# PSUM bank used for the transposed expert weights that feed the down-projection bias matmuls, on the PE and Activation sides

A Trainium2 kernel in raw Bass, reviewed for correctness before it was run.

## The reference

~~~python
import jax, jax.numpy as jnp
from jax import lax
import numpy as np
D_MODEL = 1024
BATCH = 1
SEQ = 256
DEPTH = 1
HEAD_DIM = 64
N_NSA_HEADS = 8
N_NSA_KV = 2
NSA_REP = N_NSA_HEADS // N_NSA_KV
N_FOX_HEADS = 4
N_SB_HEADS = 4
D_NSA = N_NSA_HEADS * HEAD_DIM
D_FOX = N_FOX_HEADS * HEAD_DIM
D_SB = N_SB_HEADS * HEAD_DIM
D_MIX = D_NSA + D_FOX + D_SB
N_NSA_BRANCH = 3
CMP_LEN = 32
CMP_STRIDE = 16
CMP_HIDDEN = 128
SEL_LEN = 64
SEL_TOPK = 16
WINDOW = 512
Q_BLOCK = 128
N_EXPERTS = 32
TOP_K = 4
D_EXPERT = D_MODEL
SWIGLU_LIMIT = 7.0
SWIGLU_ALPHA = 1.702
MOE_BLOCK = 256
DEEPNORM_ALPHA = (2 * DEPTH) ** 0.25
DEEPNORM_BETA = (8 * DEPTH) ** -0.25
LN_EPS = 1e-5
RMS_EPS = 1e-6
NEG_INF = -1e30
FORGET_BIAS_INIT = 3.0
COL_NSA_Q = D_NSA
COL_NSA_KV = N_NSA_BRANCH * 2 * N_NSA_KV * HEAD_DIM
COL_NSA_GATE = N_NSA_BRANCH * N_NSA_HEADS
COL_FOX_QKV = 3 * D_FOX
COL_FOX_F = N_FOX_HEADS
COL_SB_QKV = 3 * D_SB
OFF_NSA_KV = COL_NSA_Q
OFF_NSA_GATE = OFF_NSA_KV + COL_NSA_KV
OFF_FOX_QKV = OFF_NSA_GATE + COL_NSA_GATE
OFF_FOX_F = OFF_FOX_QKV + COL_FOX_QKV
OFF_SB_QKV = OFF_FOX_F + COL_FOX_F
D_IN = OFF_SB_QKV + COL_SB_QKV
kernel_name = "hybrid_nsa_fox_stickbreak_moe_deepnorm"
F32 = jnp.float32
def layer_norm(x, g, b):
    xf = x.astype(F32)
    mu = jnp.mean(xf, axis=-1, keepdims=True)
    var = jnp.mean(jnp.square(xf - mu), axis=-1, keepdims=True)
    return ((xf - mu) * lax.rsqrt(var + LN_EPS) * g + b).astype(x.dtype)
def rms_norm(x, g):
    xf = x.astype(F32)
    return xf * lax.rsqrt(jnp.mean(jnp.square(xf), axis=-1, keepdims=True) + RMS_EPS) * g
def masked_softmax(s, mask):
    s = jnp.where(mask, s.astype(F32), NEG_INF)
    p = jax.nn.softmax(s, axis=-1)
    return p * jnp.any(mask, axis=-1, keepdims=True)
def alibi_slopes(n):
    return jnp.exp2(-8.0 * jnp.arange(1, n + 1, dtype=F32) / n)
def blocks_to_seq(o):
    nqb, b, h, qb, d = o.shape
    return o.transpose(1, 0, 3, 2, 4).reshape(b, nqb * qb, h * d)
def nsa_attention(q, k_br, v_br, gates, pos_k, pos_v, w1_k, w2_k, w1_v, w2_v):
    B, H, S, dh = q.shape
    G, R = N_NSA_KV, NSA_REP
    scale = dh ** -0.5
    kc, ks, kw = k_br[0], k_br[1], k_br[2]
    vc, vs, vw = v_br[0], v_br[1], v_br[2]
    n_cmp = (S - CMP_LEN) // CMP_STRIDE + 1
    cmp_idx = jnp.arange(n_cmp)[:, None] * CMP_STRIDE + jnp.arange(CMP_LEN)[None, :]
    cmp_end = cmp_idx[:, -1]
    def compress(kv, pos, w1, w2):
        blk = kv[:, :, cmp_idx] + pos
        hid = jax.nn.gelu(blk.reshape(B, G, n_cmp, CMP_LEN * dh) @ w1)
        return hid @ w2
    k_cmp = compress(kc, pos_k, w1_k, w2_k)
    v_cmp = compress(vc, pos_v, w1_v, w2_v)
    n_blk = S // SEL_LEN
    n_sel = min(SEL_TOPK, n_blk)
    overlap = jax.nn.one_hot(cmp_idx // SEL_LEN, n_blk, dtype=F32).mean(axis=1)
    ks_blk = ks.reshape(B, G, n_blk, SEL_LEN, dh)
    vs_blk = vs.reshape(B, G, n_blk, SEL_LEN, dh)
    kw_pad = jnp.pad(kw, ((0, 0), (0, 0), (WINDOW, 0), (0, 0)))
    vw_pad = jnp.pad(vw, ((0, 0), (0, 0), (WINDOW, 0), (0, 0)))
    slopes = alibi_slopes(H).reshape(1, G, R, 1, 1)
    b_ix = jnp.arange(B)[:, None, None, None]
    g_ix = jnp.arange(G)[None, :, None, None]
    blk_ids = jnp.arange(n_blk)
    sel_off = jnp.arange(SEL_LEN)
    win_off = jnp.arange(Q_BLOCK + WINDOW)
    def block(i):
        q0 = i * Q_BLOCK
        t = q0 + jnp.arange(Q_BLOCK)
        tf = t.astype(F32)
        qb = lax.dynamic_slice_in_dim(q, q0, Q_BLOCK, axis=2).reshape(B, G, R, Q_BLOCK, dh)
        gb = lax.dynamic_slice_in_dim(gates, q0, Q_BLOCK, axis=2).reshape(B, G, R, Q_BLOCK, N_NSA_BRANCH)
        s_c = jnp.einsum('bgrqd,bgnd->bgrqn', qb, k_cmp).astype(F32) * scale \
            - slopes * (tf[:, None] - cmp_end[None, :].astype(F32))
        p_c = masked_softmax(s_c, cmp_end[None, :] <= t[:, None])
        o_c = jnp.einsum('bgrqn,bgnd->bgrqd', p_c, v_cmp)
        imp = jnp.einsum('bgrqn,nj->bgqj', p_c, overlap)
        cur = (t // SEL_LEN)[:, None]
        valid = blk_ids[None, :] <= cur
        forced = valid & ((blk_ids[None, :] == 0) | (blk_ids[None, :] >= cur - 1))
        imp = jnp.where(forced, jnp.inf, jnp.where(valid, imp, -jnp.inf))
        _, sel = lax.top_k(imp, n_sel)
        k_sel = ks_blk[b_ix, g_ix, sel].reshape(B, G, Q_BLOCK, n_sel * SEL_LEN, dh)
        v_sel = vs_blk[b_ix, g_ix, sel].reshape(B, G, Q_BLOCK, n_sel * SEL_LEN, dh)
        pos_sel = (sel[..., None] * SEL_LEN + sel_off).reshape(B, G, Q_BLOCK, n_sel * SEL_LEN)
        dist_sel = t[None, None, :, None] - pos_sel
        s_s = jnp.einsum('bgrqd,bgqkd->bgrqk', qb, k_sel).astype(F32) * scale \
            - slopes * dist_sel[:, :, None].astype(F32)
        p_s = masked_softmax(s_s, (dist_sel >= 0)[:, :, None])
        o_s = jnp.einsum('bgrqk,bgqkd->bgrqd', p_s, v_sel)
        k_win = lax.dynamic_slice_in_dim(kw_pad, q0, Q_BLOCK + WINDOW, axis=2)
        v_win = lax.dynamic_slice_in_dim(vw_pad, q0, Q_BLOCK + WINDOW, axis=2)
        pos_w = q0 - WINDOW + win_off
        dist_w = t[:, None] - pos_w[None, :]
        mask_w = (pos_w[None, :] >= 0) & (dist_w >= 0) & (dist_w < WINDOW)
        s_w = jnp.einsum('bgrqd,bgkd->bgrqk', qb, k_win).astype(F32) * scale \
            - slopes * dist_w.astype(F32)
        p_w = masked_softmax(s_w, mask_w)
        o_w = jnp.einsum('bgrqk,bgkd->bgrqd', p_w, v_win)
        o = gb[..., 0:1] * o_c + gb[..., 1:2] * o_s + gb[..., 2:3] * o_w
        return o.reshape(B, H, Q_BLOCK, dh)
    return blocks_to_seq(lax.map(block, jnp.arange(S // Q_BLOCK)))
def forgetting_attention(q, k, v, log_f):
    B, H, S, dh = q.shape
    scale = dh ** -0.5
    c = jnp.cumsum(log_f, axis=-1)
    key_pos = jnp.arange(S)
    def block(i):
        q0 = i * Q_BLOCK
        t = q0 + jnp.arange(Q_BLOCK)
        qb = lax.dynamic_slice_in_dim(q, q0, Q_BLOCK, axis=2)
        cb = lax.dynamic_slice_in_dim(c, q0, Q_BLOCK, axis=2)
        s = jnp.einsum('bhqd,bhkd->bhqk', qb, k).astype(F32) * scale \
            + cb[..., :, None] - c[..., None, :]
        p = masked_softmax(s, key_pos[None, :] <= t[:, None])
        return jnp.einsum('bhqk,bhkd->bhqd', p, v)
    return blocks_to_seq(lax.map(block, jnp.arange(S // Q_BLOCK)))
def stick_breaking_attention(q, k, v):
    B, H, S, dh = q.shape
    scale = dh ** -0.5
    key_pos = jnp.arange(S)
    def block(i):
        q0 = i * Q_BLOCK
        t = q0 + jnp.arange(Q_BLOCK)
        qb = lax.dynamic_slice_in_dim(q, q0, Q_BLOCK, axis=2)
        z = jnp.einsum('bhqd,bhkd->bhqk', qb, k).astype(F32) * scale
        strict = key_pos[None, :] < t[:, None]
        log_beta = jax.nn.log_sigmoid(z)
        log_keep = jnp.where(strict, jax.nn.log_sigmoid(-z), 0.0)
        shifted = jnp.concatenate([log_keep[..., 1:], jnp.zeros_like(log_keep[..., :1])], axis=-1)
        later = lax.cumsum(shifted, axis=3, reverse=True)
        a = jnp.where(strict, jnp.exp(log_beta + later), 0.0)
        return jnp.einsum('bhqk,bhkd->bhqd', a, v)
    return blocks_to_seq(lax.map(block, jnp.arange(S // Q_BLOCK)))
def hybrid_mixer(x, w_in, b_in, pos_k, pos_v, w1_k, w2_k, w1_v, w2_v, g_out, w_out):
    B, S, _ = x.shape
    proj = x @ w_in + b_in
    q_nsa = proj[..., :OFF_NSA_KV].reshape(B, S, N_NSA_HEADS, HEAD_DIM).transpose(0, 2, 1, 3)
    kv_nsa = proj[..., OFF_NSA_KV:OFF_NSA_GATE].reshape(
        B, S, N_NSA_BRANCH, 2, N_NSA_KV, HEAD_DIM).transpose(2, 3, 0, 4, 1, 5)
    gates = jax.nn.sigmoid(proj[..., OFF_NSA_GATE:OFF_FOX_QKV].reshape(
        B, S, N_NSA_BRANCH, N_NSA_HEADS)).transpose(0, 3, 1, 2)
    fox = proj[..., OFF_FOX_QKV:OFF_FOX_F].reshape(B, S, 3, N_FOX_HEADS, HEAD_DIM).transpose(2, 0, 3, 1, 4)
    log_f = jax.nn.log_sigmoid(proj[..., OFF_FOX_F:OFF_SB_QKV].astype(F32)).transpose(0, 2, 1)
    sb = proj[..., OFF_SB_QKV:].reshape(B, S, 3, N_SB_HEADS, HEAD_DIM).transpose(2, 0, 3, 1, 4)
    o_nsa = nsa_attention(q_nsa, kv_nsa[:, 0], kv_nsa[:, 1], gates, pos_k, pos_v, w1_k, w2_k, w1_v, w2_v)
    o_fox = forgetting_attention(fox[0], fox[1], fox[2], log_f)
    o_sb = stick_breaking_attention(sb[0], sb[1], sb[2])
    o = jnp.concatenate([
        rms_norm(o_nsa, g_out[:D_NSA]),
        rms_norm(o_fox, g_out[D_NSA:D_NSA + D_FOX]),
        rms_norm(o_sb, g_out[D_NSA + D_FOX:]),
    ], axis=-1).astype(x.dtype)
    return o @ w_out
def moe_ffn(h, router_w, router_b, w_gu, b_gu, w_dn, b_dn):
    B, S, D = h.shape
    T = B * S
    M = T * TOP_K
    xt = h.reshape(T, D)
    logits = (xt @ router_w + router_b).astype(F32)
    top_logit, top_e = lax.top_k(logits, TOP_K)
    top_w = jax.nn.softmax(top_logit, axis=-1)
    flat_e = top_e.reshape(M)
    flat_tok = jnp.repeat(jnp.arange(T, dtype=jnp.int32), TOP_K)
    flat_w = top_w.reshape(M)
    order = jnp.argsort(flat_e)
    sorted_e = flat_e[order]
    counts = jnp.bincount(flat_e, length=N_EXPERTS)
    start = jnp.cumsum(counts) - counts
    padded = (counts + MOE_BLOCK - 1) // MOE_BLOCK * MOE_BLOCK
    pad_end = jnp.cumsum(padded)
    pad_start = pad_end - padded
    dest = pad_start[sorted_e] + jnp.arange(M) - start[sorted_e]
    n_blocks = -(-M // MOE_BLOCK) + N_EXPERTS
    P = n_blocks * MOE_BLOCK
    buf_tok = jnp.zeros((P,), jnp.int32).at[dest].set(flat_tok[order])
    buf_w = jnp.zeros((P,), F32).at[dest].set(flat_w[order])
    blk_e = jnp.minimum(jnp.searchsorted(pad_end, jnp.arange(n_blocks) * MOE_BLOCK, side='right'),
                        N_EXPERTS - 1)
    def expert_block(args):
        e, tok, w = args
        xb = xt[tok]
        gu = xb @ w_gu[e] + b_gu[e]
        gate = jnp.minimum(gu[:, :D_EXPERT], SWIGLU_LIMIT)
        up = jnp.clip(gu[:, D_EXPERT:], -SWIGLU_LIMIT, SWIGLU_LIMIT)
        act = gate * jax.nn.sigmoid(SWIGLU_ALPHA * gate) * (up + 1.0)
        y = act @ w_dn[e] + b_dn[e]
        return (y * w[:, None]).astype(h.dtype)
    ys = lax.map(expert_block, (blk_e, buf_tok.reshape(n_blocks, MOE_BLOCK), buf_w.reshape(n_blocks, MOE_BLOCK)))
    out = jnp.zeros((T, D), h.dtype).at[buf_tok].add(ys.reshape(P, D))
    return out.reshape(B, S, D)
def setup_inputs(seed: int = 0) -> dict:
    key = jax.random.key(seed)
    ks = jax.random.split(key, 24)
    L = DEPTH
    def nrm(k, shape, scale):
        return jax.random.normal(k, shape, F32) * scale
    x = nrm(ks[0], (BATCH, SEQ, D_MODEL), 1.0)
    w_in = nrm(ks[1], (L, D_MODEL, D_IN), D_MODEL ** -0.5)
    b_in = nrm(ks[2], (L, D_IN), 0.01).at[:, OFF_FOX_F:OFF_SB_QKV].add(FORGET_BIAS_INIT)
    cmp_pos_k = nrm(ks[3], (L, CMP_LEN, HEAD_DIM), 0.1)
    cmp_pos_v = nrm(ks[4], (L, CMP_LEN, HEAD_DIM), 0.1)
    cmp_w1_k = nrm(ks[5], (L, CMP_LEN * HEAD_DIM, CMP_HIDDEN), (CMP_LEN * HEAD_DIM) ** -0.5)
    cmp_w2_k = nrm(ks[6], (L, CMP_HIDDEN, HEAD_DIM), CMP_HIDDEN ** -0.5)
    cmp_w1_v = nrm(ks[7], (L, CMP_LEN * HEAD_DIM, CMP_HIDDEN), (CMP_LEN * HEAD_DIM) ** -0.5)
    cmp_w2_v = nrm(ks[8], (L, CMP_HIDDEN, HEAD_DIM), CMP_HIDDEN ** -0.5)
    g_out = 1.0 + nrm(ks[9], (L, D_MIX), 0.02)
    w_out = nrm(ks[10], (L, D_MIX, D_MODEL), D_MIX ** -0.5 * DEEPNORM_BETA)
    ln1_g = 1.0 + nrm(ks[11], (L, D_MODEL), 0.02)
    ln1_b = nrm(ks[12], (L, D_MODEL), 0.02)
    router_w = nrm(ks[13], (L, D_MODEL, N_EXPERTS), D_MODEL ** -0.5)
    router_b = nrm(ks[14], (L, N_EXPERTS), 0.01)
    w_gate_up = nrm(ks[15], (L, N_EXPERTS, D_MODEL, 2 * D_EXPERT), D_MODEL ** -0.5)
    b_gate_up = nrm(ks[16], (L, N_EXPERTS, 2 * D_EXPERT), 0.01)
    w_down = nrm(ks[17], (L, N_EXPERTS, D_EXPERT, D_MODEL), D_EXPERT ** -0.5 * DEEPNORM_BETA)
    b_down = nrm(ks[18], (L, N_EXPERTS, D_MODEL), 0.01)
    ln2_g = 1.0 + nrm(ks[19], (L, D_MODEL), 0.02)
    ln2_b = nrm(ks[20], (L, D_MODEL), 0.02)
    return {'x': x, 'w_in': w_in, 'b_in': b_in, 'cmp_pos_k': cmp_pos_k, 'cmp_pos_v': cmp_pos_v,
            'cmp_w1_k': cmp_w1_k, 'cmp_w2_k': cmp_w2_k, 'cmp_w1_v': cmp_w1_v, 'cmp_w2_v': cmp_w2_v,
            'g_out': g_out, 'w_out': w_out, 'ln1_g': ln1_g, 'ln1_b': ln1_b,
            'router_w': router_w, 'router_b': router_b, 'w_gate_up': w_gate_up, 'b_gate_up': b_gate_up,
            'w_down': w_down, 'b_down': b_down, 'ln2_g': ln2_g, 'ln2_b': ln2_b}
def reference(x, w_in, b_in, cmp_pos_k, cmp_pos_v, cmp_w1_k, cmp_w2_k, cmp_w1_v, cmp_w2_v,
              g_out, w_out, ln1_g, ln1_b, router_w, router_b, w_gate_up, b_gate_up,
              w_down, b_down, ln2_g, ln2_b):
    for l in range(DEPTH):
        mix = hybrid_mixer(x, w_in[l], b_in[l], cmp_pos_k[l], cmp_pos_v[l], cmp_w1_k[l], cmp_w2_k[l],
                           cmp_w1_v[l], cmp_w2_v[l], g_out[l], w_out[l])
        x = layer_norm(DEEPNORM_ALPHA * x + mix, ln1_g[l], ln1_b[l])
        ffn = moe_ffn(x, router_w[l], router_b[l], w_gate_up[l], b_gate_up[l], w_down[l], b_down[l])
        x = layer_norm(DEEPNORM_ALPHA * x + ffn, ln2_g[l], ln2_b[l])
    return x
_drawn_inputs = setup_inputs
def setup_inputs(seed=0):
    import zlib
    import numpy as np
    out = dict(_drawn_inputs(seed))
    spreads = {}
    factors = {'cmp_pos_k': 5.325,
     'g_out': 3.272,
     'router_b': 3.138,
     'b_gate_up': 8.0,
     'b_down': 8.0,
     'ln2_g': 2.836,
     'ln2_b': 2.949}
    for name, (base, spread) in spreads.items():
        noise = np.random.default_rng([zlib.crc32(name.encode()), seed]).standard_normal(out[name].shape)
        drawn = base * np.exp(spread * noise) if base else spread * noise
        out[name] = __import__('jax').numpy.asarray(drawn.astype(out[name].dtype))
    for name, factor in factors.items():
        out[name] = (out[name] * factor).astype(out[name].dtype)
    return out
~~~

## The kernel before

This version failed with a data race:

~~~text
PsumBankConflict: PSUM bank conflict (core 0): Activation READ(PB7) and the earlier PE WRITE(PB7) both use PSUM bank 7, partitions 0-31, and nothing orders them: the earlier instruction is PE instruction #558 and engine Activation is only synchronized with PE instructions through #557. Two engines may not access one 2048-byte PSUM bank within the same 32-partition quadrant at the same time, reads included and whether or not their bytes overlap (here partitions 0-31 on PE and 0-127 on Activation): the bank is one single-ported RAM per partition and the hardware does not arbitrate. On trn2 the NEFF runs to completion and NRT reports TRAINIUM_NC_ERROR_TYPE_PSUM_COLLISION (NRT_EXEC_COMPLETED_WITH_ERR, code 1004), a colliding read can return corrupted data and a colliding Activation or DVE write is mostly dropped; measured for every pairing of a PE write, an Activation read or write and a DVE read or write in one block, clean across quadrants and across banks. Order the two with a semaphore wait, or put them on different banks. (neuron-cc's scheduler fences such pairs, in a pass concourse does not run; Tile serializes the accesses to each PSUM bank.)
Prior Instruction I-2011 :  PE Matmult wait:S[s_wts_ok]>=1 out=[dt.float32@PB7_set:[[512, 32], [1, 128]]] in=[dt.float32@K_set:[[1202, 128], [1, 128]], dt.float32@K_set+392:[[1202, 128], [1, 32]]] start_tensor_calc=True stop_tensor_calc=True tile_size=(128, 32) tile_position=(0, 0) 
[cut]
~~~

Parts that the change does not touch are left out, as marked.

~~~python
from contextlib import ExitStack
import concourse.bass as bass
from concourse import mybir
ALU = mybir.AluOpType
ACT = mybir.ActivationFunctionType
AX = mybir.AxisListType
F32 = mybir.dt.float32
BF16 = mybir.dt.bfloat16
U32 = mybir.dt.uint32
I32 = mybir.dt.int32
P = 128
TOKENS = 256
TB = TOKENS // P
D = 1024
KT = D // P
DH = 64
CMP_LEN, CMP_STRIDE, CMP_BLOCKS = 32, 16, 16
N_EXPERTS = 32
TOP_K = 4
PAIRS = N_EXPERTS // 2
IN_ORDER = 3
SLOTS = 64
XSLOTS = 32
MAX_EXTRA = (TOKENS - SLOTS) // XSLOTS
EXPERTS_PADDED = N_EXPERTS + 2
GU_CHUNKS = 4
DN_CHUNKS = 4
assert KT == 2 * GU_CHUNKS == 2 * DN_CHUNKS
ALPHA = 2.0 ** 0.25
SCALE = DH ** -0.5
LN_EPS, RMS_EPS = 1e-5, 1e-6
LIMIT, SWIGLU_ALPHA = 7.0, 1.702
MASKED = -1e30
NOT_ROUTED = -4096.0
N_ROWS, G_OUT_COL = 57, 49
GELU_C = 0.7978845608028654
C_Q, C_KC, C_VC, C_KS, C_VS, C_KW, C_VW, C_GATE = 0, 512, 640, 768, 896, 1024, 1152, 1280
C_FQ, C_FK, C_FV, C_FF, C_BQ, C_BK, C_BV, D_IN = 1304, 1560, 1816, 2072, 2076, 2332, 2588, 2844
V_SEL, V_WIN, V_GATE, V_FOX, V_F, V_SB, V_COLS = 0, 128, 256, 280, 536, 540, 796
W_IN_GROUPS = [(C_KC, C_KS), (C_KS, C_FQ), (0, C_KC), (C_FQ, C_FV), (C_FV, C_BQ), (C_BQ, C_BV), (C_BV, D_IN)]
def slope(head):
    return 2.0 ** (-8.0 * (head + 1) / 8)
def hybrid_layer(nc, x, w_in, b_in, pos_k, pos_v, w1_k, w2_k, w1_v, w2_v, g_out, w_out, ln1_g, ln1_b,
                 router_w, router_b, w_gu, b_gu, w_dn, b_dn, ln2_g, ln2_b, out):
    with ExitStack() as ctx:
        def sb(name, cols, dt=F32):
            return ctx.enter_context(nc.sbuf_tensor(name, [P, cols], dt))
        def sem(name):
            return ctx.enter_context(nc.semaphore(name))
        GU = KT * 2 * D
        WB = sb("WB", 2 * GU + KT * D)
# ... lines 52 to 77 left out
        X = sb("X", TB * D)
# ... lines 79 to 109 left out
        CT = take(TB * P, b=TB, t=P)
# ... lines 111 to 119 left out
        K = sb("K", 1202)
        take = carver(K[:, :])
        ident = take(P)
        iota_s = take(SLOTS)
        pidx = take(SLOTS)
        posm = take(EXPERTS_PADDED * TB, e=EXPERTS_PADDED, b=TB)
        wts = take(EXPERTS_PADDED * TB, e=EXPERTS_PADDED, b=TB)
        lg = take(TB * N_EXPERTS, b=TB, e=N_EXPERTS)
        msk = take(TB * N_EXPERTS, b=TB, e=N_EXPERTS)
        m8 = take(TB * 8, b=TB, e=8)
# ... lines 130 to 146 left out
        QUARTER = GU // GU_CHUNKS
# ... lines 148 to 160 left out
        V = take(TB * V_COLS, b=TB, c=V_COLS)
# ... lines 162 to 165 left out
        L = [take(768) for _ in range(3)]
        PT = [take(768) for _ in range(2)]
# ... lines 168 to 173 left out
        VCZ = take(512, h=8, d=DH)
# ... lines 175 to 211 left out
        PB = [ctx.enter_context(nc.psum_tensor(f"PB{i}", [P, 512], F32)) for i in range(8)]
# ... lines 213 to 215 left out
        ssq_acc zs zcp sps zmk spm incl arg aexp ssqm rms_in rms_p op ymix lnstat lnp x1ok x1t x1tsb lgt
        route ract rsum cntp routed xin ysb_ok ysb_dv clip cur cse xclip xcur wt_ps xa ohs oht ga
        xg_ok guc g_ok sig act at actT dn_used ct ct_sb comb xoh xga xxg xct xctd xgu gu xguc xdnc xgok xsig
        xact xat xactT xyd fout outd v_self a_self p_self lgp lgc foldok nx_ok wts_ok xgs xgt""".split()
# ... lines 220 to 233 left out
        NL = len(outputs) - 2
# ... lines 235 to 248 left out
        NU = len(units)
        NSA = 8
# ... lines 251 to 373 left out
        def _(pool):
            link = chain(pool, "p_self")
            sel_op = pool.affine_select
            link(pool.memset(ident, 0.0))
            sel_op(out=ident, in_=ident, compare_op=ALU.not_equal, fill=1.0, base=0, pattern=[[-1, P]],
                   channel_multiplier=1).then_inc(s["cst"], 1)
            link(pool.memset(causal, 0.0))
# ... lines 381 to 447 left out
        def _(act):
# ... lines 449 to 452 left out
            for b in (1, 3):
                act.wait_ge(s["xt_ps"], b + 1)
                act.activation(xT[:, 2 * b:2 * b + 2, :].rearrange("p k t -> p (k t)"), PB[b][:, :], ACT.Copy)\
                   .then_inc(s["xt_sb"], 1)
            act.wait_ge(s["kvp_ok"], 1)
# ... lines 458 to 490 left out
            def pta(u):
                act.wait_ge(s["pts"], 2 * u + 1)
                if u >= 2:
                    act.wait_ge(s["pv"], u - 1)
                act.activation(PT[u % 2][:, 0:384], PB[4][:, 0:384], ACT.Copy).then_inc(s["pta"], 1)
            def squares(i):
                kind, r = o_order[i]
# ... lines 498 to 504 left out
                link(act.activation(ssq[:, g, :] if first else sq, ps, ACT.Square))
                act.activation(oT[:, i, :], ps, ACT.Copy, scale=cols[:, G_OUT_COL + i:G_OUT_COL + i + 1]).then_inc(s["oscaled"], 1)
            for t in range(NSA + 3):
                if t < NSA:
                    exps(t)
                if t == 1:
                    act.wait_ge(s["pct"], 1)
                    act.activation(PcT, PB[5][:, 0:256], ACT.Copy).then_inc(s["pct_sb"], 1)
                if 2 <= t < NSA + 2:
                    pta(t - 2)
                if t >= 3 and units[t - 3][0] == "win":
                    squares(o_index[("nsa", units[t - 3][1])])
                if len(early) + t < NL:
                    evict(len(early) + t)
                if t == 6:
                    act.wait_ge(s["ev_dve"], ready["vf.1"][1])
                    link(act.activation(lt, V[:, :, V_F:V_F + 4], ACT.Abs))
                    link(act.activation(lt, lt, ACT.Exp, scale=-1.0))
                    act.activation(lt, lt, ACT.Ln, bias=1.0).then_inc(s["lf_act"], 1)
            for j in range(2):
                act.wait_ge(s["zcp"], j + 1)
                link(act.activation(sp[j], zc[j], ACT.Abs))
                link(act.activation(sp[j], sp[j], ACT.Exp, scale=-1.0))
                if j == 0:
                    exps(NSA)
            for j in range(2):
                act.activation(sp[j], sp[j], ACT.Ln, bias=1.0).then_inc(s["sps"], 1)
            exps(NSA + 1)
            pta(NSA)
            for j in range(2):
                act.wait_ge(s["arg"], j + 1)
                act.activation(zm[j], zm[j], ACT.Exp).then_inc(s["aexp"], 1)
                if j == 0:
                    squares(4)
                    pta(NSA + 1)
            for i in (5, 6, 7):
                squares(i)
            act.wait_ge(s["op"], 12)
            act.dma_start(bgu[0:N_EXPERTS, :], b_gu[0]).then_inc(s["bgu_ld"], 16)
            act.dma_start(bgu[32:32 + N_EXPERTS, 0:D], b_gu[0][:, D:2 * D]).then_inc(s["bgu_ld"], 16)
            for b in range(TB):
                for h in range(2):
                    act.wait_ge(s["x1t"], 2 * b + h + 1)
                    act.activation(x1T[:, 4 * h:4 * h + 4, P * b:P * b + P],
                                   PB[x1t_bank(b, h)][:, :].rearrange("p (k t) -> p k t", k=4), ACT.Copy)\
                       .then_inc(s["x1tsb"], 1)
                act.wait_ge(s["lgp"], b + 1)
                act.activation(lgT[:, b, :], PB[b][:, 0:P], ACT.Copy).then_inc(s["lgc"], 1)
            act.wait_ge(s["x1ok"], 2 * TB)
            for r in range(4):
                h = r % 2
                act.dma_start(ysb[32 * r:32 * r + 32, h, :], b_dn[0][:, 512 * h:512 * h + 512]).then_inc(s["bdn_ld"], 16)
            for b in range(TB):
                act.wait_ge(s["ract"], b + 1)
                act.activation(lg[:, b, :], lg[:, b, :], ACT.Exp).then_inc(s["rsum"], 1)
            def slots_to_sbuf(h, bank, n):
                act.wait_ge(s["ga"], n)
                act.activation(xg[:, 4 * h:4 * h + 4, :].rearrange("p k s -> p (k s)"), PB[bank][:, :], ACT.Copy)\
                   .then_inc(s["xg_ok"], 1)
            slots_to_sbuf(0, 6, 1)
            slots_to_sbuf(1, 7, 2)
            xcount = act.alloc_register("act_extra_blocks")
            act.reg_mov(xcount, 0)
            def extra_slots():
                act.reg_add(xcount, xcount, 1)
                xc = act.snap(xcount, min_val=1, max_val=96)
                act.wait_ge(s["xga"], xc)
                act.activation(xrows, PB[4][:, 0:256], ACT.Copy).then_inc(s["xgs"], 1)
                act.wait_ge(s["xgt"], xc)
                act.activation(yx[:, 0:KT * XSLOTS], PB[4][:, 256:512], ACT.Copy).then_inc(s["xxg"], 1)
            def extra_sigmoid():
                act.wait_ge(s["xgok"], act.snap(xcount, min_val=1, max_val=96))
                act.activation(act_x[0:64, :], gt[0:64, :], ACT.Gelu_apprx_sigmoid).then_inc(s["xsig"], 1)
            def extra_act_copy():
                xc = act.snap(xcount, min_val=1, max_val=96)
                act.wait_ge(s["xct"], xc)
                act.activation(CTx[:, :, :].rearrange("p b t -> p (b t)"), PB[7][:, 0:256], ACT.Copy)\
                   .then_inc(s["xctd"], 1)
                act.wait_ge(s["xat"], xc)
                act.activation(actTx[:, :, :].rearrange("p c s -> p (c s)"), PB[6][:, 0:256], ACT.Copy)\
                   .then_inc(s["xactT"], 1)
            def extra_outputs():
                act.wait_ge(s["xdnc"], act.snap(act.snap(xcount, min_val=0, max_val=96) * 4 + DN_CHUNKS, min_val=1, max_val=4 * 97))
                act.activation(yx, PB[6][:, :], ACT.Copy).then_inc(s["xyd"], 1)
            def sigmoid(n):
                act.wait_ge(s["g_ok"], n)
                act.activation(act_sb, gt, ACT.Gelu_apprx_sigmoid).then_inc(s["sig"], 1)
            def act_columns(bank, n):
                act.wait_ge(s["at"], n)
                act.activation(actT[:, :, :].rearrange("p c s -> p (c s)"), PB[bank][:, :], ACT.Copy)\
                   .then_inc(s["actT"], 1)
            def combine_weights(n):
                act.wait_ge(s["ct"], n)
                act.wait_ge(s["comb"], n)
                act.activation(CT[:, :, :].rearrange("p b t -> p (b t)"), PB[6][:, 0:256], ACT.Copy)\
                   .then_inc(s["ct_sb"], 1)
            def expert_output(e, n):
                act.wait_ge(s["dn_used"], n * DN_CHUNKS)
                act.activation(ysb[64 * e:64 * e + 64, 1, :], PB[7][64:128, :], ACT.Copy).then_inc(s["ysb_ok"], 1)
            def extra_blocks(t):
                n = act.value_load(nx[0:1, t:t + 1] if isinstance(t, int) else nx[0:1, bass.ds(t, 1)], min_val=0,
                                   max_val=MAX_EXTRA)
                with act.If(n > 0):
                    with act.Fori(0, n):
                        extra_slots()
                        extra_sigmoid()
                        extra_act_copy()
                        extra_outputs()
                act.nop()
            act.wait_ge(s["wt_ps"], 1)
            act.activation(CT[:, 0, :], PB[7][:, 0:P], ACT.Copy).then_inc(s["ysb_ok"], 1)
            sigmoid(1)
            act.wait_ge(s["nx_ok"], 1)
            extra_blocks(0)
            act_columns(5, 1)
            combine_weights(1)
            expert_output(0, 1)
            with act.Fori(0, PAIRS - 1) as i:
                sigmoid(2 * i + 2)
                slots_to_sbuf(0, 6, 2 * i + 3)
                act_columns(5, 2 * i + 2)
                slots_to_sbuf(1, 4, 2 * i + 4)
                extra_blocks(2 * i + 1)
                expert_output(1, 2 * i + 2)
                sigmoid(2 * i + 3)
                act_columns(5, 2 * i + 3)
                combine_weights(i + 2)
                extra_blocks(2 * i + 2)
                expert_output(0, 2 * i + 3)
            for b in range(TB):
                for h in range(2):
                    c = slice(512 * h, 512 * h + 512)
                    act.activation(x_plain[:, b, c].rearrange("p (q m) -> p q m", q=P),
                                   x_sb[:, b, c].rearrange("p (m q) -> p q m", q=P), ACT.Copy, scale=ALPHA)\
                       .then_inc(s["xa"], 1)
            act.wait_ge(s["ct"], PAIRS + 1)
            act.activation(CT_last[:, :, :].rearrange("p b t -> p (b t)"), PB[6][:, 0:256], ACT.Copy).then_inc(s["ct_sb"], 1)
            sigmoid(N_EXPERTS)
            act_columns(5, N_EXPERTS)
            extra_blocks(N_EXPERTS - 1)
            act.wait_ge(s["dn_used"], N_EXPERTS * DN_CHUNKS)
            act.activation(y_last[64:128, :], PB[7][64:128, :], ACT.Copy).then_inc(s["ysb_ok"], 1)
        @block.tensor
        def _(pe):
            mm_, tr = pe.matmul, pe.transpose
            def every_fourth(a, m):
                return a.rearrange("p (q m) -> p m q", m=4)[:, m, :]
            def mm(o, l, r, start, stop):
                return mm_(o, l, r, start=start, stop=stop, skip_group_check=True)
            pe.wait_ge(s["x_in"], 16)
            pe.wait_ge(s["cst"], 1)
            for b4 in range(4):
                for k in (2 * b4, 2 * b4 + 1):
                    for b in range(TB):
                        ins = tr(PB[b4][:, (k % 2) * 256 + P * b:(k % 2) * 256 + P * b + P],
                                 x_sb[:, b, P * k:P * k + P], ident)
                ins.then_inc(s["xt_ps"], 1)
            pe.wait_ge(s["rows_ld"], 16 * 8)
            tr(PB[7][:, 0:N_ROWS], rows[0:N_ROWS, :], ident[0:N_ROWS, 0:N_ROWS]).then_inc(s["rows_ps"], 1)
            pe.wait_ge(s["xt_sb"], 4)
            def project(n):
                name = outputs[n]
                base = name.split(".")[0]
                grp = fdict[base][2] if base in fdict else toks[base][3]
                pe.wait_ge(s_win[grp], 16)
                if n >= NL:
                    pe.wait_ge(s[("pta", "ptb")[n - NL]], NSA)
                elif n >= 2:
                    need(pe, outputs[n - 2])
                ps = bank_of(n)
                for k in range(KT):
                    if base in fdict:
                        c = fdict[base][1]
                        if base[0] == "q":
                            for g in range(2):
                                h0 = DH * (4 * g + c)
                                ins = mm(ps[64 * g:64 * g + 64, 0:256], w_cols(grp, k, h0, DH), xT[:, k, :],
                                         k == 0, k == KT - 1)
                        else:
                            ins = mm(ps[:, 0:256], w_cols(grp, k, c, P), xT[:, k, :], k == 0, k == KT - 1)
                    else:
                        c, w_, _, _ = toks[base]
                        b = int(name[-1])
                        ins = mm(ps[:, 0:w_], xT[:, k, P * b:P * b + P], w_cols(grp, k, c, w_), k == 0, k == KT - 1)
                ins.then_inc(s["proj"], 1)
            for n in range(8):
                project(n)
            pe.wait_ge(s["kvp_ok"], 3)
            pe.wait_ge(s["w1ld"], 32)
            for j in range(16):
                for kv in range(2):
                    t = kvp[kv][j // 8]
                    c = 36 * (j % 8) + 2 * (j // 8)
                    a = t[:, c:c + 32]
                    ins = mm(PB[4][32 * kv:32 * kv + 32, 0:P], a, w1[kv][:, j, :], j == 0, j == 15)
            ins.then_inc(s["hid"], 1)
            project(8)
            pe.wait_ge(s["hid_dve"], 2)
            tr(PB[5][:, 0:64], hx[0:64, :], ident[0:64, 0:64]).then_inc(s["hidt"], 1)
            project(9)
            pe.wait_ge(s["hidt_sb"], 1)
            pe.wait_ge(s["smalls"], 48)
            mm(PB[6][0:64, 0:32], w2sb[:, 0:DH], hidT[:, 0:32], True, True)
            mm(PB[6][64:128, 0:32], w2sb[:, 0:DH], hidT[:, 0:32], True, True)
            mm(PB[7][:, 0:DH], hidV, w2sb[:, DH:2 * DH], True, True).then_inc(s["kcv"], 1)
            project(10)
            pe.wait_ge(s["kcv_sb"], 1)
            need(pe, "q3")
            for b in range(TB):
                for r in range(4):
                    ins = mm(PB[4][:, 128 * b + 32 * r:128 * b + 32 * r + 32], qn[:, r, P * b:P * b + P], kcz,
                             b == 0 and r == 0, True)
            ins.then_inc(s["csc"], 1)
            project(11)
            def scores(u):
                kind, r = units[u]
# ... lines 721 to 731 left out
            def transposes(u):
                pe.wait_ge(s["scaled"], u + 1)
                l = L[u % 3]
                for h in range(2):
# ... lines 736 to 739 left out
                    if u == NSA:
                        need(pe, outputs[NL + h])
                    tr(PB[4 + h][:, 0:P], l[:, P * h:P * h + P], ident)
                    tr(PB[4 + h][:, P:256], l[:, 256 + 256 * h:384 + 256 * h], ident)
                    tr(PB[4 + h][:, 256:384], l[:, 384 + 256 * h:512 + 256 * h], ident).then_inc(s["pts"], 1)
            def values(u):
                kind, r = units[u]
# ... lines 747 to 776 left out
            for t in range(NSA + 3):
                if t < NSA:
                    scores(t)
                if t == 1:
                    pe.wait_ge(s["pc"], 1)
                    for b in range(TB):
                        ins = tr(PB[5][:, P * b:P * b + P], Lc[:, P * b:P * b + P], ident)
                    ins.then_inc(s["pct"], 1)
                if 2 <= t < NSA + 2:
# ... lines 786 to 870 left out
            for b in range(TB):
                for h in range(2):
                    pe.wait_ge(s["x1ok"], 2 * b + h + 1)
                    if b == 1 and h == 0:
                        pe.wait_ge(s["ymix"], 12)
                    for k in range(4):
                        ins = tr(PB[x1t_bank(b, h)][:, P * k:P * k + P],
                                 x_sb[:, b, P * (4 * h + k):P * (4 * h + k) + P], ident)
                        if k < 2:
                            ins.then_inc(s[("xguc", "xdnc")[k]], 1)
                    ins.then_inc(s["x1t"], 1)
                if b == 0:
                    pe.wait_ge(s["ymix"], 11)
                for k in range(KT):
                    if k % 4 == 0:
                        pe.wait_ge(s["x1tsb"], 2 * b + k // 4 + 1)
                    q = 32 * (k % 4)
                    ins = mm(PB[b][q:q + 32, 0:P], rw[:, k, :], x1T[:, k, P * b:P * b + P], k < 4, k >= 4)
                ins.then_inc(s["lgp"], 1)
                pe.wait_ge(s["lgc"], b + 1)
                mm(PB[b][:, 256:256 + N_EXPERTS], lgT[:, b, :], fold, True, True).then_inc(s["lgt"], 1)
            pe.wait_ge(s["route"], 1)
            mm(PB[2][:, 0:32], before[:, 0:P], msk[:, 0, :], True, False)
            mm(PB[2][:, 32:64], before[:, P:256], msk[:, 0, :], False, False)
            mm(PB[2][:, 64:96], before[:, P:256], msk[:, 0, :], False, False)
            pe.wait_ge(s["route"], 2)
            mm(PB[2][:, 32:64], before[:, 0:P], msk[:, 1, :], False, False)
            mm(PB[2][:, 64:96], before[:, P:256], msk[:, 1, :], False, True).then_inc(s["cntp"], 1)
            acc = lambda b, h: PB[2 * b + h]
            def gather(h, bank, parts=range(4)):
                for k in parts:
                    for b in range(TB):
                        ins = mm(PB[bank][:, P * k:P * k + P], x_sb[:, b, P * (4 * h + k):P * (4 * h + k) + P],
                                 oh[:, b, :], k == 0 and b == 0, b == TB - 1)
                if k == 3:
                    ins.then_inc(s["ga"], 1)
            def combine(parts=range(4)):
                for n in parts:
                    b, h = n // 2, n % 2
                    ins = mm(acc(b, h)[:, :], CT[:, b, :], ysb[:, h, :], False, False)
                if n == 3:
                    ins.then_inc(s["comb"], 1)
            def gate_up_chunk(c, e):
                for k in range(2 * c, 2 * c + 2):
                    for n in range(4):
                        ins = mm(PB[4 + n // 2][64 * (n % 2):64 * (n % 2) + 64, :], xg[:, k, 64 * e:64 * e + 64],
                                 gu_slot[e][:, k, 512 * n:512 * n + 512], k == 0, False)
                return ins
            def extra_gate_up_chunk(c, e):
                for k in range(2 * c, 2 * c + 2):
                    for n in range(4):
                        ins = mm(PB[6][32 * n:32 * n + 32, :], xgx[:, k % 2, k // 2, :],
                                 gu_slot[e][:, k, 512 * n:512 * n + 512], k == 0, False)
                return ins
            def gate_up_bias(e):
                for n in range(4):
                    r = 32 * (n // 2)
                    ins = mm(PB[4 + n // 2][64 * (n % 2):64 * (n % 2) + 64, :], sel[r:r + 32, e, :],
                             bgu[r:r + 32, 512 * (n % 2):512 * (n % 2) + 512], False, True)
                return ins
            def extra_gate_up_bias(e):
                for n in range(4):
                    ins = mm(PB[6][32 * n:32 * n + 32, :], sel[0:32, e, 0:XSLOTS],
                             bgu[0:32, 512 * n:512 * n + 512], False, True)
                return ins
            def gate_up(e, loaded, n):
                for c in range(GU_CHUNKS):
                    pe.wait_ge(s_gul[e][c], 16 * loaded)
                    gate_up_chunk(c, e).then_inc(s["guc"], 1)
                pe.wait_ge(s["oht"], n)
                gate_up_bias(e).then_inc(s["gu"], 1)
            def down_chunk(c):
                for k in range(2 * c, 2 * c + 2):
                    for h in range(2):
                        ins = mm(PB[7][64 * h:64 * h + 64, :], actT[:, k % 4, 64 * (k // 4):64 * (k // 4) + 64],
                                 dn_slot[:, k, 512 * h:512 * h + 512], k == 0, k == KT - 1)
                return ins
            def extra_down_chunk(c):
                for k in range(2 * c, 2 * c + 2):
                    for h in range(2):
                        r = 64 * h + 32 * (k % 2)
                        ins = mm(PB[6][r:r + 32, :], actTx[:, k % 4, 32 * (k // 4):32 * (k // 4) + 32],
                                 dn_slot[:, k, 512 * h:512 * h + 512], k < 2, k >= KT - 2)
                return ins
            def down(e, loaded, n, first=False):
                pe.wait_ge(s["actT"], n)
                if not first:
                    pe.wait_ge(s["ysb_ok"], n)
                    pe.wait_ge(s["ysb_dv"], n - 1)
                for c in range(DN_CHUNKS):
                    pe.wait_ge(s_dnl[e][c], 16 * loaded)
                    down_chunk(c).then_inc(s["dn_used"], 1)
            def act_transposes(n):
                pe.wait_ge(s["act"], n)
                for c in range(4):
                    ins = tr(PB[5][:, P * c:P * c + P], every_fourth(act_sb, c), ident)
                ins.then_inc(s["at"], 1)
            def weight_transposes():
                for b in range(TB):
                    ins = tr(PB[6][:, P * b:P * b + P], ohw[:, b, :], ident)
                ins.then_inc(s["ct"], 1)
            pe.wait_ge(s["ohs"], 1)
            gather(0, 6)
            gather(1, 7)
            def expert_weight_transposes():
                pe.wait_ge(s["wts_ok"], 1)
                for r in range(4):
                    ins = mm(PB[7][32 * r:32 * r + 32, 0:P], lg[:, r // 2, :], ident, True, True)
                ins.then_inc(s["wt_ps"], 1)
            def expert_biases():
                pe.wait_ge(s["nx_ok"], 1)
                for r in range(4):
                    b, h = r // 2, r % 2
                    mm(acc(b, h)[:, :], CT[32 * r:32 * r + 32, 0, :], ysb[32 * r:32 * r + 32, h, :], True, False)
            xcount = pe.alloc_register("pe_extra_blocks")
            pe.reg_mov(xcount, 0)
            def extra_gather():
                pe.reg_add(xcount, xcount, 1)
                xc = pe.snap(xcount, min_val=1, max_val=96)
                pe.wait_ge(s["xoh"], xc)
                for b in range(TB):
                    for q in range(4):
                        ins = mm(PB[4][32 * q:32 * q + 32, 0:256], ohx[:, b, :], x_sb[:, b, 256 * q:256 * q + 256],
                                 b == 0, b == TB - 1)
                ins.then_inc(s["xga"], 1)
                pe.wait_ge(s["xgs"], xc)
                for h in range(2):
                    ins = tr(PB[4][:, 256 + P * h:256 + P * h + P], xrows[:, P * h:P * h + P], ident)
                ins.then_inc(s["xgt"], 1)
                pe.wait_ge(s["xxg"], xc)
            def extra_act_transposes():
                xc = pe.snap(xcount, min_val=1, max_val=96)
                pe.wait_ge(s["xact"], pe.snap(xc + 1, min_val=2, max_val=97))
                for b in range(TB):
                    ins = tr(PB[7][:, P * b:P * b + P], ohwx[:, b, :], ident)
                ins.then_inc(s["xct"], 1)
                for c in range(4):
                    ins = tr(PB[6][:, 64 * c:64 * c + 64], every_fourth(act_x[0:64, :], c), ident[0:64, 0:64])
                ins.then_inc(s["xat"], 1)
            def extra_combine():
                xc = pe.snap(xcount, min_val=1, max_val=96)
                pe.wait_ge(s["xyd"], xc)
                for b in range(TB):
                    for h in range(2):
                        mm(acc(b, h)[:, :], CTx[64 * h:64 * h + 64, b, :], yx[64 * h:64 * h + 64, :], False, False)
            def extra_blocks(e, loaded, t, pb4_pb6_copied, copies, outputs_copied):
                count = pe.value_load(nx[0:1, t:t + 1] if isinstance(t, int) else nx[0:1, bass.ds(t, 1)], min_val=0,
                                      max_val=MAX_EXTRA)
                with pe.If(count > 0):
                    with pe.Fori(0, count):
                        pe.wait_ge(s[pb4_pb6_copied], copies)
                        extra_gather()
                        for c in range(GU_CHUNKS):
                            extra_gate_up_chunk(c, e).then_inc(s["xguc"], 1)
                        extra_gate_up_bias(e).then_inc(s["xgu"], 1)
                        pe.wait_ge(s["ysb_ok"], outputs_copied + 1)
                        if not (isinstance(outputs_copied, int) and outputs_copied == 0):
                            pe.wait_ge(s["ysb_dv"], outputs_copied)
                        extra_act_transposes()
                        xc = pe.snap(xcount, min_val=1, max_val=96)
                        pe.wait_ge(s["xctd"], xc)
                        pe.wait_ge(s["xactT"], xc)
                        for c in range(DN_CHUNKS):
                            pe.wait_ge(s_dnl[e][c], 16 * loaded)
                            extra_down_chunk(c).then_inc(s["xdnc"], 1)
                        extra_combine()
                pe.nop()
            expert_weight_transposes()
            pe.wait_ge(s["xg_ok"], 2)
            pe.wait_ge(s["bgu_ld"], 32)
            gate_up(0, 1, 1)
            pe.wait_ge(s["ysb_ok"], 1)
            pe.wait_ge(s["bdn_ld"], 64)
            expert_biases()
            extra_blocks(0, 1, 0, "act", 1, 0)
            act_transposes(1)
            weight_transposes()
            down(0, 1, 1, first=True)
            with pe.Fori(0, PAIRS - 1) as i:
                gate_up(1, i + 1, 2 * i + 2)
                pe.wait_ge(s["ohs"], i + 2)
                pe.wait_ge(s["ct_sb"], i + 1)
                gather(0, 6)
                pe.wait_ge(s["g_ok"], 2 * i + 2)
                gather(1, 4, range(2))
                act_transposes(2 * i + 2)
                gather(1, 4, range(2, 4))
                extra_blocks(1, i + 1, 2 * i + 1, "xg_ok", 2 * i + 4, 2 * i + 1)
                down(1, i + 1, 2 * i + 2)
                pe.wait_ge(s["xg_ok"], 2 * i + 4)
                gate_up(0, i + 2, 2 * i + 3)
                pe.wait_ge(s["ysb_ok"], 2 * i + 3)
                pe.wait_ge(s["ysb_dv"], 2 * i + 2)
                combine(range(3))
                act_transposes(2 * i + 3)
                weight_transposes()
                combine(range(3, 4))
                extra_blocks(0, i + 2, 2 * i + 2, "ct_sb", i + 2, 2 * i + 2)
                down(0, i + 2, 2 * i + 3)
            def outputs_of_30(b):
                for h in range(2):
                    mm(acc(b, h)[:, :], CT[0:64, b, :], ysb[0:64, h, :], False, False)
            def last_weight_transposes():
                pe.wait_ge(s["ohs"], PAIRS + 2)
                pe.wait_ge(s["ct_sb"], PAIRS)
                for b in range(TB):
                    ins = tr(PB[6][:, P * b:P * b + P], ohw_last[:, b, :], ident)
                ins.then_inc(s["ct"], 1)
            for c in range(GU_CHUNKS):
                pe.wait_ge(s_gul[1][c], 16 * PAIRS)
                gate_up_chunk(c, 1).then_inc(s["guc"], 1)
                if c == 0:
                    pe.wait_ge(s["ysb_ok"], N_EXPERTS)
                    pe.wait_ge(s["ysb_dv"], N_EXPERTS - 1)
                if c < 2:
# ... lines 1086 to 1091 left out
            for b in range(TB):
                for h in range(2):
                    mm(acc(b, h)[:, :], ident, x_plain[:, b, 512 * h:512 * h + 512], False, False)
            pe.wait_ge(s["ct_sb"], PAIRS + 1)
            act_transposes(N_EXPERTS)
            extra_blocks(1, PAIRS, N_EXPERTS - 1, "xg_ok", 2 * PAIRS, N_EXPERTS - 1)
            down(1, PAIRS, N_EXPERTS)
            pe.wait_ge(s["ysb_ok"], N_EXPERTS + 1)
            pe.wait_ge(s["ysb_dv"], N_EXPERTS)
            for b in range(TB):
# ... lines 1102 to 1105 left out
        def _(dve):
# ... lines 1107 to 1109 left out
            dve.wait_ge(s["cst"], 1)
            link(tt(fold, ident[:, 0:32], ident[:, 32:64], ALU.add))
            link(tt(fold, fold, ident[:, 64:96], ALU.add))
            tt(fold, fold, ident[:, 96:128], ALU.add).then_inc(s["foldok"], 1)
            for r in range(4):
                for g in range(2):
# ... lines 1116 to 1355 left out
            def route(b):
                dve.wait_ge(s["lgt"], b + 1)
                link(tt(lg[:, b, :], PB[b][:, 256:256 + N_EXPERTS], rb, ALU.add))
                link(dve.max(m8[:, b, :], lg[:, b, :]))
                link(dve.max_index(idx8[:, 8 * b:8 * b + 8], m8[:, b, :], lg[:, b, :]))
                link(cp(idx4f[:, 4 * b:4 * b + 4], idx8[:, 8 * b:8 * b + 4]))
                link(tt(oh4[:, b, :, :], iota_s[:, 0:N_EXPERTS].unsqueeze(2).broadcast_to([P, N_EXPERTS, 4]),
                        idx4f[:, 4 * b:4 * b + 4].unsqueeze(1).broadcast_to([P, N_EXPERTS, 4]), ALU.is_equal))
                dve.tensor_reduce(msk[:, b, :], oh4[:, b, :, :], AX.X, ALU.add).then_inc(s["route"], 1)
                ts(lg[:, b, :], lg[:, b, :], m8[:, b, 0:1], None, ALU.subtract).then_inc(s["ract"], 1)
            dve.wait_ge(s["x1ok"], 2 * TB)
            route(0)
# ... lines 1368 to 1390 left out
            for b in range(TB):
                dve.wait_ge(s["rsum"], b + 1)
                link(dve.tensor_tensor_reduce(lg[:, b, :], lg[:, b, :], msk[:, b, :], 1.0, 0.0, ALU.mult, ALU.add,
                                              row1[:, b:b + 1]))
                link(dve.reciprocal(row1[:, b:b + 1], row1[:, b:b + 1]))
                link(ts(lg[:, b, :], lg[:, b, :], row1[:, b:b + 1], None, ALU.mult))
                ins = cp(wts[:, 0:N_EXPERTS, b], lg[:, b, :])
                if b == 0:
                    link(ins)
# ... lines 1400 to 1538 left out
_INS = ['x', 'w_in', 'b_in', 'cmp_pos_k', 'cmp_pos_v', 'cmp_w1_k', 'cmp_w2_k', 'cmp_w1_v', 'cmp_w2_v', 'g_out', 'w_out',
        'ln1_g', 'ln1_b', 'router_w', 'router_b', 'w_gate_up', 'b_gate_up', 'w_down', 'b_down', 'ln2_g', 'ln2_b']
_OUTS = [((1, 256, 1024), 'float32')]
def kernel(**inputs):
# ... lines 1543 to 1548 left out
    for name in _INS:
        a = _np.ascontiguousarray(inputs[name])
        arrays[f"in_{name}_dram"] = a
        args.append(nc.dram_tensor(f"in_{name}_dram", a.shape, _mybir.dt.from_np(a.dtype), kind="ExternalInput").ap())
    for i, (shape, dtype) in enumerate(_OUTS):
        dt = _mybir.dt.from_np(_np.dtype(dtype))
        args.append(nc.dram_tensor(f"out_{i}_dram", shape, dt, kind="ExternalOutput").ap())
# ... lines 1556 to 1559 left out
~~~

## The change

The routing weights in `lg` are transposed on the PE, four copies in four 32-partition quadrants. The Activation engine copies them to `CT[:, 0, :]`, and `expert_biases` uses them to seed the four accumulators with the weighted down-projection biases. The transposes can be issued while the second half of the gathered slots is still being copied out of PB7. The change places them in PB1, an accumulator bank that is idle between the router logits and the bias seeding, and reads them from there.

~~~diff
--- before.py
+++ after.py
@@ -611,9 +611,9 @@
                         extra_act_copy()
                         extra_outputs()
                 act.nop()
             act.wait_ge(s["wt_ps"], 1)
-            act.activation(CT[:, 0, :], PB[7][:, 0:P], ACT.Copy).then_inc(s["ysb_ok"], 1)
+            act.activation(CT[:, 0, :], PB[1][:, 0:P], ACT.Copy).then_inc(s["ysb_ok"], 1)
             sigmoid(1)
             act.wait_ge(s["nx_ok"], 1)
             extra_blocks(0)
             act_columns(5, 1)
@@ -974,9 +974,9 @@
             gather(1, 7)
             def expert_weight_transposes():
                 pe.wait_ge(s["wts_ok"], 1)
                 for r in range(4):
-                    ins = mm(PB[7][32 * r:32 * r + 32, 0:P], lg[:, r // 2, :], ident, True, True)
+                    ins = mm(PB[1][32 * r:32 * r + 32, 0:P], lg[:, r // 2, :], ident, True, True)
                 ins.then_inc(s["wt_ps"], 1)
             def expert_biases():
                 pe.wait_ge(s["nx_ok"], 1)
                 for r in range(4):
~~~

## The check

The check is the build for the chip, then a run in the instruction-level simulator with its race detector on. The run must end, and the outputs must be finite and agree with the reference within bounds. The ways it can end:

A. it passes
B. a data race: two accesses to the same memory (SBUF, PSUM or DRAM) that nothing orders, a PSUM bank conflict among them
C. a semaphore race: a wait that different increments can meet, or an increment or clear that is not ordered with a wait and can change what the wait sees
D. deadlock or hang: instructions wait on each other for ever, whether the build finds the cycle, the simulator stops, or the run times out
E. NaN or inf turns up in an output or on the way
F. wrong values: finite, but they differ from the reference by more than the check allows
G. a read of memory that was never written or still holds another tile's data, or an access out of bounds
H. the build refuses the kernel: no space, an operand or instruction that the hardware rules do not allow, or a check of the builder such as low-precision accumulation
I. the chip stops the program with an error

## The review, before the run

**The reported conflict.** `slots_to_sbuf(1, 7, 2)` reads all of PB7 after `ga` reaches 2. In the old code the PE went on to write PB7 after only `pe.wait_ge(s["wts_ok"], 1)`. With the transposes in PB1, the next PE write to PB7 is either `extra_act_transposes` or `down(0, 1, 1, first=True)`. Both come after `pe.wait_ge(s["xg_ok"], 2)` in program order, so the Activation read is finished. `first=True` skips the `ysb_ok` wait, but PB7 no longer has a reader that this wait would have to cover.

**PB1, earlier users.** This is the place that deserves the least trust, because PB1 is `acc(0, 1)` and also the logits bank for b = 1.
- Activation reads `PB[b][:, 0:P]` into `lgT`. The PE waits `lgc >= 2` before its own fold matmul, so this read is done.
- DVE reads `PB[1][:, 256:288]` in `route(1)`. That add is linked ahead of the `tensor_reduce` that increments `route`. The PE waits `route >= 2` before the last two count matmuls, and `wts_ok` comes later still, after `rsum`.
- The x1 transposes have some hidden `x1t_bank`. Their Activation reads are covered by the `x1tsb` waits up to 4.
- The attention output mix is closed by `ymix >= 12`, waited on before the b = 1 transposes.

**PB1, the new pair.** Four PE matmuls write quadrants 0 to 3, and `wt_ps` is raised on the last. The PSUM page of the Trainium skill says matmul writes land in issue order, so one increment covers all four. Activation waits `wt_ps >= 1` and reads `PB[1][:, 0:P]`; both sides of the diff name the same bank.

**PB1, the next writer.** `expert_biases` writes `acc(0, 1)` with start=True at r = 1. It is preceded by `pe.wait_ge(s["ysb_ok"], 1)`. The first `ysb_ok` increment is the CT copy itself. The next one, in `expert_output(0, 1)`, follows it on the same engine and needs `dn_used >= 4`. So 1 can only mean that the copy has finished. Between the two, `gate_up(0, 1, 1)` touches only PB4 and PB5.

**Accumulation flags.** Each transpose starts its own quadrant, and the skill's PSUM page makes the zero region bank by quadrant, so no transpose clears another's bits. The bias matmul starts all 128 partitions and 512 columns, so neither logits nor transposed weights survive into the sum. No accumulation group is open in PB1 at that point.

**Values.** Quadrant r holds `lg[:, r // 2, :]` transposed. `expert_biases` uses rows 32r with b = r // 2 and h = r % 2, which matches the `b_dn` layout loaded into `ysb`. The bank does not enter the arithmetic. `bdn_ld >= 64` equals four DMAs of 16.

**CT reuse.** `combine_weights(1)` overwrites CT after `ct >= 1`. That comes from `weight_transposes`, which the PE issues after `expert_biases` has read CT.

**Counts.** `wt_ps` is 1 against 1. `ysb_ok` is 1 + 32 at the end, against `N_EXPERTS + 1`. `ct` is 1 + 15 + 1 = 17 = `PAIRS + 1`, and `ct_sb` is the same. `comb` needs one increment before the loop, since `combine_weights(1)` waits for 1 and the first visible increment is in trip 0. The visible code gives `xguc` and `xdnc` such head starts, and `xact` is waited at `xc + 1`, so the `comb` head start probably sits in an omitted part. The edit does not affect it.

**Deadlock.** No wait is added or moved. The PE needs `wts_ok` from DVE, which needs `rsum` from Activation. Activation issues `rsum` before it blocks on `ga` or `wt_ps`. There is no cycle.

**Residual risk.** The earlier run stopped at this conflict, so later phases of this version have not been observed. The visible ordering of PB4 to PB7 and the accumulators holds up.

A 86%, B 5%, C 1%, D 3%, E 1%, F 2%, G 1%, H 0.5%, I 0.5%

Forecast: A

## The result

The version deadlocked.

~~~text
DeadlockException: Deadlock detected!
simulate(): machine quiescent with 47 timeline(s) still parked — deadlock:
  core 0 I-1063: parked on SemWait { wait: SyncWait { sync_type: semaphore, id: 199, ant_name: Some("s_comb"), wait_mode: sem_ge_imm, wait_value: Some(1), wait_reg: None }, receive_overhead_ns: 8 }
  core 0 I-1065: parked on DeviceAcquire { device: Engine { engine: Activation, component: WAIT_STAGE }, role: OTHER, parts: DeviceParts { mask: 65535, mode: 0 } }
  core 0 I-1067: parked on DeviceAcquire { device: Engine { engine: Activation, component: WAIT_STAGE }, role: OTHER, parts: DeviceParts { mask: 65535, mode: 0 } }
  core 0 I-2268: parked on DeviceAcquire { device: Engine { engine: PE, component: WAIT_STAGE }, role: OTHER, parts: DeviceParts { mask: 65535, mode: 0 } }
  core 0 I-2268: parked on SemWait { wait: SyncWait { sync_type: semaphore, id: 198, ant_name: Some("s_ct_sb"), wait_mode: sem_ge_reg, wait_value: None, wait_reg: Some("PE_tmp_2215") }, receive_overhead_ns: 29 }
  core 0 I-2269: parked on DeviceAcquire { device: Engine { engine: PE, component: WAIT_STAGE }, role: OTHER, parts: DeviceParts { mask: 65535, mode: 0 } }
  core 0 I-2270: parked on DeviceAcquire { device: Engine { engine: PE, component: WAIT_STAGE }, role: OTHER, parts: DeviceParts { mask: 65535, mode: 0 } }
  core 0 I-2271: parked on DeviceAcquire { device: Engine { engine: PE, component: WAIT_STAGE }, role: OTHER, parts: DeviceParts { mask: 65535, mode: 0 } }
  core 0 I-2272: parked on DeviceAcquire { device: Engine { engine: PE, component: WAIT_STAGE }, role: OTHER, parts: DeviceParts { mask: 65535, mode: 0 } }
  core 0 I-2273: parked on DeviceAcquire { device: Engine { engine: PE, component: WAIT_STAGE }, role: OTHER, parts: DeviceParts { mask: 65535, mode: 0 } }
  core 0 I-2274: parked on DeviceAcquire { device: Engine { engine: PE, component: WAIT_STAGE }, role: OTHER, parts: DeviceParts { mask: 65535, mode: 0 } }
  core 0 I-2275: parked on DeviceAcquire { device: Engine { engine: PE, component: WAIT_STAGE }, role: OTHER, parts: DeviceParts { mask: 65535, mode: 0 } }
  core 0 I-2277: parked on DeviceAcquire { device: Engine { engine: PE, component: ISSUE_QUEUE }, role: OTHER, parts: DeviceParts { mask: 65535, mode: 0 } }
  core 0 I-3583: parked on SemWait { wait: SyncWait { sync_type: semaphore, id: 192, ant_name: Some("s_sig"), wait_mode: sem_ge_reg, wait_value: None, wait_reg: Some("DVE_tmp_3576") }, receive_overhead_ns: 7 }
[cut]
~~~

## The repair

A later version passed the same check. Against the failing version:

~~~diff
--- before.py
+++ after.py
@@ -975,19 +975,20 @@
             def expert_weight_transposes():
                 pe.wait_ge(s["wts_ok"], 1)
                 for r in range(4):
                     ins = mm(PB[1][32 * r:32 * r + 32, 0:P], lg[:, r // 2, :], ident, True, True)
                 ins.then_inc(s["wt_ps"], 1)
             def expert_biases():
                 pe.wait_ge(s["nx_ok"], 1)
                 for r in range(4):
                     b, h = r // 2, r % 2
-                    mm(acc(b, h)[:, :], CT[32 * r:32 * r + 32, 0, :], ysb[32 * r:32 * r + 32, h, :], True, False)
+                    ins = mm(acc(b, h)[:, :], CT[32 * r:32 * r + 32, 0, :], ysb[32 * r:32 * r + 32, h, :], True, False)
+                ins.then_inc(s["comb"], 1)
             xcount = pe.alloc_register("pe_extra_blocks")
             pe.reg_mov(xcount, 0)
             def extra_gather():
                 pe.reg_add(xcount, xcount, 1)
                 xc = pe.snap(xcount, min_val=1, max_val=96)
                 pe.wait_ge(s["xoh"], xc)
                 for b in range(TB):
                     for q in range(4):
                         ins = mm(PB[4][32 * q:32 * q + 32, 0:256], ohx[:, b, :], x_sb[:, b, 256 * q:256 * q + 256],
~~~

## Why

The fault is a count on `comb` that is one short, in lines the change does not touch. `combine_weights(n)` on Activation waits `act.wait_ge(s["ct"], n)` and then `act.wait_ge(s["comb"], n)`. It is called once before the pair loop, as `combine_weights(1)`, and once per trip as `combine_weights(i + 2)`. In the code shown, only `combine` raises `comb`, through `if n == 3: ins.then_inc(s["comb"], 1)`. No `combine` call appears between `gather(1, 7)` and the loop on the PE; the first is inside trip 0.

Code order on Activation: `act_columns(5, 1)`, then `combine_weights(1)`, whose `comb >= 1` wait precedes the copy that raises `ct_sb`, then `expert_output(0, 1)`, then the loop.

Code order on the PE: `expert_biases()`, `weight_transposes()` (which makes `ct` 1), `down(0, 1, 1, first=True)`. Then trip 0 runs `gate_up(1, i + 1, 2 * i + 2)`, the `ohs` wait and `pe.wait_ge(s["ct_sb"], i + 1)`, which is `ct_sb >= 1`. Only later in that trip comes `combine(range(3, 4))`, the first `comb` increment.

So Activation, before its `ct_sb` increment, waits for a `comb` increment that lies past the PE's `ct_sb` wait. The PE waits for the `ct_sb` increment that lies past Activation's `comb` wait. Neither can move.

The message fits. I-1063 is parked on `s_comb` with immediate value 1; in the code shown only `combine_weights(1)` makes that wait with an immediate 1. I-2268 is parked on `s_ct_sb` with a register value from `PE_tmp_2215`, as a wait inside a `Fori` would be. With `ct_sb` still 0, the first such wait the PE meets is `i + 1` in trip 0. The other instructions parked on the Activation and PE `WAIT_STAGE`, and the one on the PE `ISSUE_QUEUE`, are consistent with work queued behind these two. The `s_sig` wait with a `DVE_tmp` register fits a consumer of `sigmoid(2 * i + 2)`, which Activation has not reached.

The repair names the last of the four bias matmuls as `ins` and adds `ins.then_inc(s["comb"], 1)`. The bias matmuls are the first reads of `CT` by the accumulators, so this is the increment that belongs to `n = 1`. After trip i the count is 1 + (i + 1) = i + 2, which is what `combine_weights(i + 2)` asks. The last trip, i = 14, reaches 16 against a wait for 16. Without it every trip would be one short, had the first wait been passed.

It is a cure. The wait is needed in the loop: `weight_transposes` raises `ct` before `combine(range(3, 4))` reads `CT`, so `ct` alone would not protect that last read. For `n = 1` the order was already given by `ct`, since `weight_transposes` follows `expert_biases` on the PE; there the increment chiefly repairs the count.

The move from PB7 to PB1 has nothing to do with the deadlock. The old version has the same `comb` lines, but its run stopped earlier at the bank conflict. The repair keeps PB1 and passes, so the move stands.

Not settled: the message names no engine for I-1063 and no register value for I-2268, and its list is cut. The DVE line behind the `s_sig` wait is not shown.

## On a chip

It would very likely hang on a chip as well, since the two waits depend on each other in the program itself and do not hinge on timing. This rests on the code and on the Trainium skill's page on debugging hangs, which lists an unsatisfiable set of semaphore waits as a cause of kernel hangs and describes the execution timeout that follows; no chip run is shown.

## The review in hindsight

The review found the exact discrepancy and then set it aside: "`comb` needs one increment before the loop, since `combine_weights(1)` waits for 1 and the first visible increment is in trip 0." It went on: "so the `comb` head start probably sits in an omitted part." That was assumed by analogy with `xguc` and `xdnc`, without checking what a missing head start would do. Some PE lines were left out, so a head start there could not be excluded by reading.

The code did show how serious the question was. The natural place for the increment is after the first reads of `CT`, in `expert_biases`. That function and everything on the PE from there to the loop is printed, and none of it raises `comb`. Following the pair onward, `pe.wait_ge(s["ct_sb"], i + 1)` stands ahead of `combine` in trip 0, and in the code shown `ct_sb` is raised only after the `comb` wait. Unless an omitted line raises `comb` or `ct_sb`, that is a complete cycle.

The deadlock paragraph followed only `wts_ok`, `rsum`, `ga` and `wt_ps`, and argued from "No wait is added or moved." That says nothing about waits the earlier run had not reached, a limit the review itself stated under residual risk. With the mismatch in hand, 3% for D was far too low. "The edit does not affect it" was true, but the check covers the whole kernel.

The PB1 analysis was right: the repair keeps that bank and passes.

## What to carry to other kernels

When a run stopped at an early fault, nothing after that point has been tested, so a fix for it has to be followed by counting the later semaphores too, even those the edit does not touch. For a semaphore that guards reuse of a buffer across a loop, find the increment that meets the first wait before the loop, and check that this increment does not itself sit behind something the waiter must release. A count that looks one short is a suspected deadlock until the missing increment has been found on a line.
